# A change to a kernel

A Trainium2 kernel in Tile. Each change is traced through the code before it is run; then its result is given, and at the end why.

## The inputs

From the reference program:

~~~python
D_MODEL = 1024
BATCH = 1
SEQ = 512
DEPTH = 1
R_HEADS = 8
R_HEAD_DIM = 64
R_WIDTH = R_HEADS * R_HEAD_DIM
DECAY_LORA = 64
ICLR_LORA = 64
GATE_LORA = 160
LNX_EPS = 64e-5
R_COLS = 3 * R_WIDTH + DECAY_LORA + ICLR_LORA + GATE_LORA
N_Q_HEADS = 8
N_KV_HEADS = 2
GQA = N_Q_HEADS // N_KV_HEADS
HEAD_DIM = 64
N_WIDTH = N_Q_HEADS * HEAD_DIM
KV_WIDTH = N_KV_HEADS * HEAD_DIM
N_COLS = N_WIDTH + 6 * KV_WIDTH + 3 * N_Q_HEADS
CMP_BLOCK = 32
CMP_STRIDE = 16
CMP_HIDDEN = 256
SEL_BLOCK = 64
SEL_TOPK = 16
WINDOW = 512
Q_BLOCK = 128
ROPE_THETA = 500000.0
ROT_DIM = HEAD_DIM // 4
IN_COLS = R_COLS + N_COLS
MIX_WIDTH = R_WIDTH + N_WIDTH
D_FF = ((8 * D_MODEL + 3 * 256 - 1) // (3 * 256)) * 256
NORM_EPS = 1e-6
MASK = -1e30
FORCE = 1e6
kernel_name = "hymba_rwkv7_nsa_hybrid_layer"
~~~

The reference program's inputs, by name, type and shape:

~~~text
x: float32 [1, 512, 1024]
positions: int32 [1, 512]
norm_mix: float32 [1, 1024]
w_in: float32 [1, 1024, 3128]
mu_shift: float32 [1, 1824]
w0: float32 [1, 512]
w2: float32 [1, 64, 512]
a0: float32 [1, 512]
a2: float32 [1, 64, 512]
g2: float32 [1, 160, 512]
k_k: float32 [1, 512]
k_a: float32 [1, 512]
r_k: float32 [1, 8, 64]
lnx_w: float32 [1, 512]
lnx_b: float32 [1, 512]
pe_k: float32 [1, 32, 64]
wk1: float32 [1, 2048, 256]
bk1: float32 [1, 256]
wk2: float32 [1, 256, 64]
pe_v: float32 [1, 32, 64]
wv1: float32 [1, 2048, 256]
bv1: float32 [1, 256]
wv2: float32 [1, 256, 64]
w_out: float32 [1, 1024, 1024]
norm_ffn: float32 [1, 1024]
w_gate: float32 [1, 1024, 2816]
w_up: float32 [1, 1024, 2816]
w_down: float32 [1, 2816, 1024]
norm_final: float32 [1024]
~~~

## The kernel

This version passes the check below. Parts that the changes do not touch are left out, as marked.

~~~python
import math
from contextlib import ExitStack
import concourse.bass as bass
import concourse.tile as tile
from concourse import mybir
from concourse._compat import with_exitstack
F32 = mybir.dt.float32
F32R = mybir.dt.float32r
BF16 = mybir.dt.bfloat16
I32 = mybir.dt.int32
AF = mybir.ActivationFunctionType
OP = mybir.AluOpType
AX = mybir.AxisListType
PSUM = bass.MemoryType.PSUM
S, D = 512, 1024
NT, KB = S // 128, D // 128
RW, NW = 512, 512
RCOLS, INC = 1824, 3128
DFF = 2816
HD = 64
NCH = S // 64
EPS, LNX_EPS = 1e-6, 64e-5
MASK = -1e30
DECAY = math.exp(-0.5)
INV_FREQ = [1.0, 0.1939227432012558, 0.03760603070259094, 0.007292664609849453, 0.0014142135623842478,
            0.00027424818836152554, 5.3182957344688475e-05, 1.0313385246263351e-05]
TWO_PI = 6.283185
def turn_parts(n, bits=12):
    from fractions import Fraction
    pi = Fraction(314159265358979323846264338327950288419716939937510582097494459, 10 ** 62)
    rest, parts, unit = 1 / (2 * pi), [], Fraction(1, 2 ** 14)
    for _ in range(n):
        q = int(rest / unit)
        parts.append(float(q * unit))
        rest -= q * unit
        unit /= 2 ** bits
    return parts
@with_exitstack
def hybrid_layer(ctx: ExitStack, tc: tile.TileContext, x, positions, norm_mix, w_in, mu_shift, w0, w2, a0, a2,
                 g2, k_k, k_a, r_k, lnx_w, lnx_b, pe_k, wk1, bk1, wk2, pe_v, wv1, bv1, wv2, w_out, norm_ffn,
                 w_gate, w_up, w_down, norm_final, out):
    nc = tc.nc
    PE, DVE, ACT, POOL = nc.tensor, nc.vector, nc.scalar, nc.gpsimd
    sb = ctx.enter_context(tc.tile_pool(name="sb", bufs=1))
    pp = ctx.enter_context(tc.tile_pool(name="pp", bufs=1, space=PSUM))
    PS_BUFS = {"mm": 3, "s": 2, "pt": 2, "o": 1}
    def ps(tag, shape=(128, 512), dtype=F32):
        return pp.tile(list(shape), dtype, name="ps_" + tag, tag=tag, bufs=PS_BUFS[tag])
    SB_BUFS = {"L": 4, "b8": 6, "t4": 3, "t2": 5, "t2r": 1, "wraw": 2, "whi": 2, "wlo": 2}
    def st(shape, tag, bufs=1, dtype=F32):
        return sb.tile(list(shape), dtype, name=tag, tag=tag, bufs=SB_BUFS.get(tag, bufs))
    xf = x.rearrange("b s d -> (b s) d")
    of = out.rearrange("b s d -> (b s) d")
    w_in, w_out, w_gate, w_up, w_down = (w.rearrange("l a b -> (l a) b") for w in (w_in, w_out, w_gate, w_up, w_down))
    def bcast_row(v):
        return bass.AP(tensor=v.tensor, offset=v.offset, ap=[[0, 128], [1, D]])
    def load(src, n):
        b = src.shape[0] // 128
        raw = st([128, 2048], "wraw")[:, 0:b * n].rearrange("p (k n) -> p k n", n=n)
        nc.sync.dma_start(raw, src.rearrange("(k p) n -> p k n", p=128))
        return raw
    kvw = RCOLS + NW
    ident = st([128, 128], "ident")
    POOL.memset(ident, 1.0)
    POOL.affine_select(ident, ident, pattern=[[1, 128]], compare_op=OP.is_equal, fill=0.0, base=0, channel_multiplier=-1)
    eps_t = st([128, 2], "eps")
    POOL.memset(eps_t[:, 0:1], EPS)
    POOL.memset(eps_t[:, 1:2], LNX_EPS)
    xt = st([128, NT, D], "L")
    gain = st([128, D], "t4")
    nc.sync.dma_start(xt[:, 0], xf[0:128])
    nc.sync.dma_start(gain, bcast_row(norm_mix))
# ... lines 73 to 75 left out
    raw1 = load(w_in[:, 1536:1792], 256)
    def split(src, hi, lo):
        ACT.activation(hi, src, AF.Copy)
        DVE.tensor_sub(lo, src, hi.bitcast(F32))
    def parts(raw):
        b, n = raw.shape[1:]
        hi = st([128, 2048], "whi", 2, F32R)
        lo = st([128, 2048], "wlo", 2, F32R)
        v = [t[:, 0:b * n].rearrange("p (k n) -> p k n", n=n) for t in (hi, lo)]
        with tc.high_priority():
            for k in range(0, b, max(b // 2, 1)):
                e = k + max(b // 2, 1)
                split(raw[:, k:e], v[0][:, k:e], v[1][:, k:e])
        return v
    def weights(src, n):
        return parts(load(src, n))
    def mm3(o, lh, ll, rh, rl, start, stop):
        PE.matmul(o, lh, rh, start=start, stop=False)
        PE.matmul(o, lh, rl, start=False, stop=False)
        PE.matmul(o, ll, rh, start=False, stop=stop)
    def rstd_of(src, tag):
        junk = st([128, D], "t2", dtype=BF16)
        ss = st([128, 3], tag + "ss", 4)
        ACT.activation(junk, src, AF.Square, accum_out=ss[:, 0:1])
        ACT.activation(ss[:, 1:2], ss[:, 0:1], AF.Sqrt, scale=1.0 / D, bias=eps_t[:, 0:1])
        DVE.reciprocal(ss[:, 2:3], ss[:, 1:2])
        return ss[:, 2:3]
    def norm_transposed(src, gain, hT, lT):
        xn2 = st([128, 2, D], "b8")
        for t in range(NT):
# ... lines 106 to 125 left out
    rows, per, posf4 = scr[0:64, 0:128], scr[0:32, 128:256], scr[0:4, 256:384]
# ... lines 127 to 129 left out
    at = 0
# ... lines 131 to 154 left out
    POOL.affine_select(negb, negb, pattern=[[-1, 128]], compare_op=OP.is_ge, fill=MASK, base=0, channel_multiplier=1)
# ... lines 156 to 166 left out
    POOL.affine_select(cvalid, cvalid, pattern=[[128, NT], [-16, 32]], compare_op=OP.is_ge, fill=0.0, base=-31, channel_multiplier=1)
# ... lines 168 to 188 left out
    pt = ps("pt")
# ... lines 190 to 194 left out
    def col(name, i):
        return cs[:, row0[name] + i:row0[name] + i + 1]
# ... lines 197 to 209 left out
    invf = st([128, 8], "invf")
# ... lines 211 to 214 left out
    POOL.tensor_scalar(y_, ang, 4097.0, None, op0=OP.mult)
# ... lines 216 to 219 left out
    def mod(v, magic):
        POOL.tensor_scalar(z_, v, magic, None, op0=OP.add)
        POOL.tensor_scalar(t_, z_, -magic, None, op0=OP.add)
        POOL.tensor_sub(v, v, t_)
    ONE = 1.5 * 2.0 ** 23
# ... lines 225 to 233 left out
    POOL.tensor_scalar(cosf, acc, 0.25, None, op0=OP.add)
    mod(cosf, ONE)
    rope = st([128, 2, 5, 16], "rope")
# ... lines 237 to 244 left out
    def proj_tile(w, c0, m=128):
        p = ps("mm")
        for k in range(KB):
            mm3(p[0:m], w[0][:, k, c0:c0 + m], w[1][:, k, c0:c0 + m], xh[:, k], xl[:, k], k == 0, k == KB - 1)
        return p
    def proj_tok(w, t):
        n = w[0].shape[2]
        p = ps("mm")
        sl = slice(t * 128, (t + 1) * 128)
        for k in range(KB):
            mm3(p[:, 0:n], xh[:, k, sl], xl[:, k, sl], w[0][:, k], w[1][:, k], k == 0, k == KB - 1)
        return p[:, 0:n]
    def mix(p, j, o, m=128):
        tm = st([128, S + 1], "t2")
        POOL.memset(tm[0:m, 0:1], 0.0)
        ACT.activation(tm[0:m, 1:S + 1], p[0:m], AF.Copy, scale=cs[0:m, j:j + 1])
        DVE.scalar_tensor_tensor(o, p[0:m], omu[0:m, j:j + 1], tm[0:m, 0:S], op0=OP.mult, op1=OP.add)
    def rotate(o, src, tab, n, scale=1.0):
        m = src.shape[0]
        ACT.activation(o[:, :, 16:64], src[:, :, 16:64], AF.Copy, scale=scale)
        ta = st([128, 8, 16], "rot", 2)[0:m, 0:n]
        tb = st([128, 8, 16], "rot", 2)[0:m, 0:n]
        cosv, sinv = tab
        DVE.tensor_mul(ta, src[:, :, 0:16], cosv[:, None, :].to_broadcast([m, n, 16]))
        for a in (0, 8):
            DVE.tensor_mul(tb[:, :, a:a + 8], src[:, :, 8 - a:16 - a], sinv[:, None, a:a + 8].to_broadcast([m, n, 8]))
        POOL.tensor_add(o[:, :, 0:16], ta, tb)
    def ch(v):
        return v.rearrange("p (c t) -> p c t", t=64)
    T = {}
# ... lines 275 to 303 left out
        T.update(cum=sig, ah=ah, gl=gl)
    def job_tail(w):
# ... lines 306 to 310 left out
        gates = st([128, NT, 24], "gates")
        p = ps("pt")
# ... lines 313 to 315 left out
        T.update(gt=gt, gates=gates)
# ... lines 317 to 322 left out
        dend = st([128, 4, NCH], "dend")
        DVE.tensor_copy(dend, ep[:, :, :, 64])
        T.update(ep=ep, em=em, dend=dend)
    def head_rows(src, i, tag):
        p = ps(tag, (128, NT, 2))
        for t in range(NT):
            PE.matmul(p[:, t], src[:, t * 128:t * 128 + 128], ones2[:, 0:128:64], start=True, stop=True)
        return p
    def job_k(half):
        def f(w):
            if half == 0:
                T["rar"] = st([128, 4, 2, S], "L")
                T["tb"] = st([128, 2, 4, S], "L")
                T["rk"] = st([128, 4, S], "b8")
                T["rb"] = st([128, 4, S], "b8")
            ep, em, ah = T["ep"], T["em"], T["ah"]
            for j in range(2):
                i = half * 2 + j
                kx, sq, kn, tk = (T["tb"][:, i % 2, n] for n in range(4))
                mix(proj_tile(w, j * 128), 4 + i, kx)
                ACT.activation(sq, kx, AF.Square, scale=col("k_k", i))
                p = head_rows(sq, i, "s")
                rn = st([128, NT, 2], "rn", 2)
                DVE.tensor_scalar(rn, p, 1e-24, None, op0=OP.max)
                ACT.activation(rn, rn, AF.Sqrt)
                DVE.reciprocal(rn, rn)
                rx = sq.rearrange("p (t q d) -> p t q d", t=NT, q=2)
                ACT.activation(rx, rn[:, :, :, None].to_broadcast([128, NT, 2, 64]), AF.Copy)
                p = ps("s")
                for t in range(NT):
                    PE.transpose(p[:, t * 128:t * 128 + 128], rx[:, t].rearrange("p q d -> p (q d)"), ident)
                DVE.scalar_tensor_tensor(kn, kx, col("k_k", i), p, op0=OP.mult, op1=OP.mult)
                DVE.tensor_mul(ch(T["rar"][:, i, 0]), ch(kn), ep[:, i, :, 0:64])
                bt = sq
                DVE.scalar_tensor_tensor(bt, kn, -1.0, ah[:, i], op0=OP.mult, op1=OP.mult)
                DVE.tensor_mul(T["rb"][:, i], bt, em[:, i])
                POOL.tensor_scalar(tk, ah[:, i], col("k_a", i), oka[:, i:i + 1], op0=OP.mult, op1=OP.add)
                POOL.tensor_mul(tk, tk, kx)
                POOL.tensor_mul(T["rk"][:, i], tk, em[:, i])
        return f
    def job_r(half):
        def f(w):
            for j in range(2):
                i = half * 2 + j
                rx = st([128, S], "t2")
                mix(proj_tile(w, j * 128), i, rx)
                DVE.tensor_mul(ch(T["rar"][:, i, 1]), ch(rx), T["ep"][:, i, :, 1:65])
            if half == 1:
                solve()
        return f
    def solve():
        rar, rb = T["rar"], T["rb"]
        abc = st([128, NT, 8, 2, 64], "L")
        for t in range(NT):
            for par in range(2):
                p = ps("s", (128, 4, 128))
                q = slice(par * 64, par * 64 + 64)
                for i in range(4):
                    for c in range(2):
                        s0 = t * 128 + c * 64
                        PE.matmul(p[c * 64:c * 64 + 64, i], rb[q, i, s0:s0 + 64], rar[q, i, :, s0:s0 + 64], start=True, stop=True)
                DVE.tensor_mul(abc[:, t].rearrange("p (i q) a s -> p i q (a s)", q=2)[:, :, par], p,
                               amask.rearrange("p a s -> p (a s)")[:, None, :].to_broadcast([128, 4, 128]))
        blk = st([128, 32, 32], "t4")
        for q in range(4):
            nc.sync.dma_start(dblk[32 * q:32 * q + 32].rearrange("m s t -> s m t"),
                              abc[32 * q:32 * q + 32].rearrange("p t h a s -> p (t h) a s")[:, :, 0, 32 * (q % 2):32 * (q % 2) + 32])
        nc.sync.dma_start(blk, dblk)
        inv = st([128, 32, 32], "t4")
        POOL.memset(inv, 0.0)
        invd = inv.rearrange("p a b -> p (a b)")
        POOL.memset(bass.AP(tensor=invd.tensor, offset=invd.offset, ap=[list(invd.ap[0]), [33, 32]]), 1.0)
        tsol = st([128, 256], "t2")
        for s in range(31):
            n = 31 - s
            tv = tsol[:, 0:(s + 1) * n].rearrange("p (a b) -> p a b", b=n)
            DVE.tensor_mul(tv, inv[:, 0:s + 1, s:s + 1].to_broadcast([128, s + 1, n]),
                           blk[:, s:s + 1, s + 1:32].to_broadcast([128, s + 1, n]))
            DVE.tensor_add(inv[:, 0:s + 1, s + 1:32], inv[:, 0:s + 1, s + 1:32], tv)
        nc.sync.dma_start(dinv, inv)
        T["abc"] = abc
    def job_v(half):
        def f(w):
            if half == 0:
                T["rv"] = st([128, 4, S], "b8")
            for j in range(2):
                i = half * 2 + j
                mix(proj_tile(w, j * 128), 8 + i, T["rv"][:, i])
        return f
    def job_kv(b):
        def f(w):
            if b == 0:
                kvtok = st([128, 2, NT, 2, 2, 64], "b8")
                T["ktok"], T["vtok"] = kvtok[:, 0], kvtok[:, 1]
            for t in range(NT):
                p = proj_tok(w, t).rearrange("p (h d) -> p h d", d=64)
                for o, h0 in ((T["ktok"], 0), (T["vtok"], 2)):
                    rotate(o[:, t, b], p[:, h0:h0 + 2], (rope[:, 0, t], rope[:, 1, t]), 2)
        return f
    def job_q(half):
        def f(w):
            if half == 0:
                T["qtok"] = st([128, NT, 8, 64], "b8")
            for t in range(NT):
                p = proj_tok(w, t).rearrange("p (h d) -> p h d", d=64)
                rotate(T["qtok"][:, t, half * 4:half * 4 + 4], p, (ropeq[:, 0, t], ropeq[:, 1, t]), 4, 0.125)
        return f
    dr = ctx.enter_context(tc.tile_pool(name="dr", bufs=1, space=bass.MemoryType.DRAM))
    dblk = dr.tile([128, 32, 32], F32, name="dblk")
    dinv = dr.tile([128, 32, 32], F32, name="dinv")
    def cols(c0, n=256):
        return lambda: load(w_in[:, c0:c0 + n], n)
    def load_tail():
        raw = st([128, 2048], "wraw")[:, 0:448].rearrange("p (k n) -> p k n", n=56)
        nc.sync.dma_start(raw[:, :, 0:32], w_in[:, 1792:1824].rearrange("(k p) n -> p k n", p=128))
        nc.sync.dma_start(raw[:, :, 32:56], w_in[:, 3104:3128].rearrange("(k p) n -> p k n", p=128))
        return raw
    jobs = [(None, job_cmp), (None, job_lat), (load_tail, job_tail),
            (cols(512), job_k(0)), (cols(768), job_k(1)), (cols(0), job_r(0)), (cols(256), job_r(1)),
            (cols(1024), job_v(0)), (cols(1280), job_v(1)),
# ... lines 443 to 445 left out
    for n, (_, f) in enumerate(jobs):
        if n + 2 < len(jobs):
            raws.append(jobs[n + 2][0]())
        wn = parts(raws.pop(0)) if n + 1 < len(jobs) else None
        f(w)
        w = wn
    xk = T["xk"]
    hidT = st([128, 2, 2, 64], "hidT")
    for a, (w1, b1) in enumerate(((wk1, "bk1"), (wv1, "bv1"))):
        win = st([128, 16, 2, 32], "t4")
        POOL.memset(win[:, :, :, 31], 0.0)
        for j in range(16):
            DVE.tensor_scalar(win[:, j, :, 0:31], xk[:, a, :, j:j + 241:8], pet[:, a, j:j + 1], None, op0=OP.add)
        w1m = w1.rearrange("l a b -> (l a) b")
        ph = [ps("s"), ps("s")]
# ... lines 461 to 472 left out
    for u in range(2):
        PE.matmul(p[0:64, 0:64], hidT[:, 0, u], wc2[:, 0, u], start=u == 0, stop=u == 1)
    kct = st([64, 1, 64], "t2")
    rotate(kct, p[0:64, 0:64].rearrange("p (h d) -> p h d", h=1), (rope[0:64, 0, 4], rope[0:64, 1, 4]), 1)
    vcb = st([128, 2, 4, 64], "lora")
    POOL.memset(vcb, 0.0)
    for g in range(2):
        p = ps("s")
        rep = st([128, 2, 4, 32], "t2")
        ACT.activation(rep, hidT[:, 1, :, None, g * 32:g * 32 + 32].to_broadcast([128, 2, 4, 32]), AF.Copy)
        for u in range(2):
            PE.matmul(p[:, 0:64], rep[:, u].rearrange("p a n -> p (a n)"), wc2[:, 1, u], start=u == 0, stop=u == 1)
        for h in range(4):
            DVE.tensor_copy(vcb[h * 32:h * 32 + 32, g, h], p[h * 32:h * 32 + 32, 0:64])
    rar, abc, rb, rk_, rv, dend, gl, gt = (T[n] for n in ("rar", "abc", "rb", "rk", "rv", "dend", "gl", "gt"))
    akd = st([128, 8, 2, 128], "whi")
    rbx = st([128, 2, 8, 128], "whi")
    ybz = st([128, 2, 8, 128], "wlo")
    ybd, az = ybz[:, 0], ybz[:, 1]
    P = az
    qt2 = st([128, 2048], "wlo")
    Q = qt2[:, 0:1024].rearrange("p (h n) -> p h n", h=8)
    tmpA, tmpB = (qt2[:, 1024 + 512 * i:1536 + 512 * i].rearrange("p (i s) -> p i s", i=4) for i in range(2))
    wuv = st([128, 2048], "wraw")
    WU = wuv[:, 0:1024].rearrange("p (h n) -> p h n", h=8)
    vt, bt = (wuv[:, 1024 + 512 * i:1536 + 512 * i].rearrange("p (h n) -> p h n", h=8) for i in range(2))
    krys = st([128, 4, 512], "wraw")
    kt = krys[:, 0].rearrange("p (h n) -> p h n", h=8)
    rh, yh, ys = (krys[:, i].rearrange("p (i s) -> p i s", i=4) for i in (1, 2, 3))
    mst = st([128, 2, 4, 64], "smask")
    for z in (akd, rbx, ybd):
        POOL.memset(z, 0.0)
    rbd, b12 = rbx[:, 0], rbx[:, 1]
    yr = st([128, 4, S], "b8")
    M = None
    for t in range(NT):
        tl = slice(t * 128, t * 128 + 128)
        for q in range(4):
            nc.sync.dma_start(ybd[32 * q:32 * q + 32, :, 32 * q:32 * q + 32],
                              dinv[32 * q + t * 8:32 * q + t * 8 + 8].rearrange("h r s -> r h s"))
        for c in range(2):
            cr = slice(c * 64, c * 64 + 64)
            ACT.activation(rbd[cr, :, cr], abc[cr, t, :, 1], AF.Copy)
            ACT.activation(b12[c * 64:c * 64 + 32, :, c * 64 + 32:c * 64 + 64], abc[c * 64:c * 64 + 32, t, :, 0, 32:64], AF.Copy)
        for par in range(2):
            p = ps("mm", (128, 4, 128))
            q = slice(par * 64, par * 64 + 64)
            for i in range(4):
                for c in range(2):
                    s0 = t * 128 + c * 64
                    PE.matmul(p[c * 64:c * 64 + 64, i], rk_[q, i, s0:s0 + 64], rar[q, i, :, s0:s0 + 64], start=True, stop=True)
            for c in range(2):
                cr = slice(c * 64, c * 64 + 64)
                DVE.tensor_mul(akd.rearrange("p (i q) a s -> p i q a s", q=2)[cr, :, par, :, cr], p[cr].rearrange("p i (a s) -> p i a s", a=2),
                               amask[cr, None].to_broadcast([64, 4, 2, 64]))
        dv = dend[:, :, 2 * t:2 * t + 2, None].to_broadcast([128, 4, 2, 64])
        def scaled(src, o):
            DVE.tensor_mul(o.rearrange("p i (c s) -> p i c s", c=2), src[:, :, tl].rearrange("p i (c s) -> p i c s", c=2), dv)
            return o
        for src, o in ((rar[:, :, 0, tl], az[:, :, 0:64]), (rv[:, :, tl], vt), (scaled(rb, tmpA), bt), (scaled(rk_, tmpB), kt)):
            p = ps("mm", (128, 4, 128))
            for i in range(4):
                PE.transpose(p[:, i], src[:, i], ident)
            pv = p.rearrange("p i (q d) -> p (i q) d", q=2)
            if o is vt:
                vs = st([128, 8], "vs", 2)
                DVE.tensor_reduce(vs, pv, axis=AX.X, op=OP.add)
                DVE.scalar_tensor_tensor(o, vs[:, :, None].to_broadcast([128, 8, 64]), -1.0 / 64, pv, op0=OP.mult, op1=OP.add)
            else:
                ACT.activation(o, pv, AF.Copy)
        p = ps("mm", (128, 8, 64))
        for h in range(8):
            PE.matmul(p[:, h], akd[:, h, 0], vt[:, h], start=True, stop=True)
        ACT.activation(az[:, :, 64:128], p, AF.Copy)
        for l, r, o in ((ybd, az, Q), (b12, Q, P), (ybd, P, WU)):
            for h0 in (0, 4):
                p = ps("mm", (128, 4, 128))
                for h in range(4):
                    PE.matmul(p[:, h], l[:, h0 + h], r[:, h0 + h], start=True, stop=True)
                if o is WU:
                    DVE.tensor_add(o[:, h0:h0 + 4], p, Q[:, h0:h0 + 4])
                else:
                    ACT.activation(o[:, h0:h0 + 4], p, AF.Copy)
        p = ps("mm", (128, 4, 128))
        for h in range(8):
            i, q = h // 2, slice((h % 2) * 64, (h % 2) * 64 + 64)
            PE.matmul(p[q, i], WU[:, h, 0:64], rbd[:, h], start=True, stop=True)
        DVE.tensor_add(rh, p, rar[:, :, 1, tl])
        p = ps("mm", (128, 4, 128))
        for h in range(8):
            i, q = h // 2, slice((h % 2) * 64, (h % 2) * 64 + 64)
            PE.matmul(p[q, i], vt[:, h], akd[:, h, 1], start=True, stop=False)
            PE.matmul(p[q, i], WU[:, h, 64:128], rbd[:, h], start=False, stop=True)
        ACT.activation(yh, p, AF.Copy)
        for c in range(2):
            cg = 2 * t + c
            cr = slice(c * 64, c * 64 + 64)
            p = ps("mm", (128, 2, 4, 64))
            for h in range(8):
                i, q = h // 2, slice((h % 2) * 64, (h % 2) * 64 + 64)
                PE.matmul(p[q, 0, i], WU[cr, h, 0:64], bt[cr, h], start=True, stop=True)
                PE.matmul(p[q, 1, i], bt[cr, h], WU[cr, h, 64:128], start=True, stop=False)
                PE.matmul(p[q, 1, i], kt[cr, h], vt[cr, h], start=False, stop=True)
            pg = st([128, 2, 4, 64], "t2r", 1)
            phi, gam = pg[:, 0], (pg[:, 1] if M is not None else mst[:, 0])
            POOL.tensor_mul(phi, ident2[:, None, :].to_broadcast([128, 4, 64]), dend[:, :, cg:cg + 1].to_broadcast([128, 4, 64]))
            DVE.tensor_add(phi, phi, p[:, 0])
            ACT.activation(gam, p[:, 1], AF.Copy)
            if M is not None:
                for par in range(2):
                    q = slice(par * 64, par * 64 + 64)
                    py = ps("mm", (128, 4, 64))
                    for i in range(4):
                        PE.matmul(py[q, i], M[q, i], rh[q, i, cr], start=True, stop=True)
                    DVE.tensor_add(ys[q, :, cr], py[q], yh[q, :, cr])
                Mn = mst[:, cg % 2]
                for par in range(2):
                    q = slice(par * 64, par * 64 + 64)
                    pm = ps("mm", (128, 4, 64))
                    for i in range(4):
                        PE.matmul(pm[q, i], phi[q, i], M[q, i], start=True, stop=True)
                    DVE.tensor_add(Mn[q], pm[q], gam[q])
                M = Mn
            else:
                DVE.tensor_copy(ys[:, :, cr], yh[:, :, cr])
                M = gam
        ACT.activation(tmpA, ys, AF.Square)
        p = ps("mm", (128, 4, 2))
        for i in range(4):
            PE.matmul(p[:, i], tmpA[:, i], ones2[:, 0:128:64], start=True, stop=True)
        rn = st([128, NT, 2], "rn", 2)
        ACT.activation(rn, p, AF.Sqrt, scale=1.0 / 64, bias=eps_t[:, 1:2])
        DVE.reciprocal(rn, rn)
        p = ps("mm", (128, 4, 128))
        ACT.activation(tmpA.rearrange("p i (q d) -> p i q d", q=2), rn[:, :, :, None].to_broadcast([128, NT, 2, 64]), AF.Copy)
        for i in range(4):
            PE.transpose(p[:, i], tmpA[:, i], ident)
        yc = yr[:, :, tl]
        DVE.tensor_mul(yc, ys, p)
        for i in range(4):
            DVE.scalar_tensor_tensor(tmpB[:, i], rar[:, i, 1, tl], col("r_k", i), rk_[:, i, tl], op0=OP.mult, op1=OP.mult)
        p = ps("mm", (128, 4, 128))
        PE.matmul(p, ones2, tmpB, start=True, stop=True)
        DVE.tensor_mul(tmpB, p, rv[:, :, tl])
        def cb(name):
            return cs[:, row0[name]:row0[name] + 4, None].to_broadcast([128, 4, 128])
        DVE.tensor_mul(yc, yc, cb("lnx_w"))
        POOL.tensor_add(tmpB, tmpB, cb("lnx_b"))
        DVE.tensor_add(yc, yc, tmpB)
        p = ps("mm", (128, 4, 128))
        for i in range(4):
            PE.matmul(p[:, i], g2a[:, i * 128:i * 128 + 128], gl[:, tl], start=True, stop=False)
            PE.matmul(p[:, i], g2b[:, i * 128:i * 128 + 128], gt[0:32, tl], start=False, stop=True)
        DVE.tensor_mul(yc, yc, p)
    qtok, ktok, vtok, gates = (T[n] for n in ("qtok", "ktok", "vtok", "gates"))
    qT = st([128, 8, S], "L", dtype=F32R)
    kA = st([128, 2, 2, 2, S], "L", dtype=F32R)
    kcA = st([128, 2, 64], "kcA", dtype=F32R)
    kc2 = st([64, 4, 64], "t2", dtype=F32R)
    for a in range(2):
        ACT.activation(kc2[:, a], kct[:, 0], AF.Copy)
    for a in range(2):
        DVE.tensor_sub(kc2[:, 2 + a], kct[:, 0], kc2[:, 0].bitcast(F32))
    p = ps("s")
    for a in range(2):
        PE.transpose(p[:, a * 64:a * 64 + 64], kc2[:, 2 * a:2 * a + 2].rearrange("p a d -> p (a d)").bitcast(F32), ident[0:64, 0:64])
    ACT.activation(kcA, p[:, 0:128].rearrange("p (a n) -> p a n", a=2), AF.Copy)
    for t in range(NT):
        q2 = st([128, 8, 2, 64], "t4", 1, F32R)
        qs = qtok[:, t]
        ACT.activation(q2[:, :, 0], qs, AF.Copy)
        DVE.tensor_sub(q2[:, :, 1], qs, q2[:, :, 0].bitcast(F32))
        for h0 in (0, 4):
            p = ps("s", (128, 4, 128))
            for h in range(4):
                PE.transpose(p[:, h], q2[:, h0 + h].rearrange("p a d -> p (a d)").bitcast(F32), ident)
            ACT.activation(qT[:, h0:h0 + 4, t * 128:t * 128 + 128], p, AF.Copy)
        k2 = st([128, 4, 4, 64], "t4", 1, F32R)
        ks = ktok[:, t].rearrange("p b g d -> p (b g) d")
        for a in range(2):
            ACT.activation(k2[:, :, a], ks, AF.Copy)
        for a in range(2):
            DVE.tensor_sub(k2[:, :, 2 + a], ks, k2[:, :, 0].bitcast(F32))
        for a in range(2):
            p = ps("s", (128, 4, 128))
            for h in range(4):
                PE.transpose(p[:, h], k2[:, h, 2 * a:2 * a + 2].rearrange("p a d -> p (a d)").bitcast(F32), ident)
            ACT.activation(kA[:, :, :, a, t * 128:t * 128 + 128].rearrange("p b g s -> p (b g) s"), p, AF.Copy)
    yn = st([128, 4, S], "b8")
    for t in range(NT):
        n = (t + 1) * 128
        ql = slice(t * 128, t * 128 + 128)
        gv = gates[:, t].rearrange("p (h b) -> p b h", b=3)
        yt = st([128, 8, 64], "t2")
        for b in range(3):
            den = st([128, 8], "den", 2)
            po = ps("o", (128, 8, 64))
            if b == 0:
                pc = ps("s", (128, 8, 32))
                for h in range(8):
                    g = h // 4
                    for a in range(2):
                        PE.matmul(pc[:, h], qT[:, h, ql], kcA[:, a, g * 32:g * 32 + 32], start=a == 0, stop=a == 1)
                sc = st([128, 8, 32], "t2")
                mx = st([128, 8], "mx", 2)
                DVE.tensor_add(sc, pc, cneg[:, t, None, :].to_broadcast([128, 8, 32]))
                DVE.tensor_reduce(mx, sc, axis=AX.X, op=OP.max)
                DVE.tensor_sub(sc, sc, mx[:, :, None].to_broadcast([128, 8, 32]))
                ACT.activation(sc, sc, AF.Exp)
                DVE.tensor_reduce(den, sc, axis=AX.X, op=OP.add)
                POOL.tensor_mul(sc, sc, cvalid[:, t, None, :].to_broadcast([128, 8, 32]))
                p = ps("pt", (128, 2, 128))
                for g in range(2):
                    PE.transpose(p[:, g], sc[:, g * 4:g * 4 + 4].rearrange("p h n -> p (h n)"), ident)
                pcT = st([128, 2, 128], "t2")
                ACT.activation(pcT, p, AF.Copy)
                for g in range(2):
                    PE.matmul(po[:, g * 4:g * 4 + 4], pcT[:, g], vcb[:, g].rearrange("p h d -> p (h d)"), start=True, stop=True)
            else:
                for h in range(8):
                    g = h // 4
                    pS = ps("s")
                    for a in range(2):
                        PE.matmul(pS[:, 0:n], qT[:, h, ql], kA[:, b - 1, g, a, 0:n], start=a == 0, stop=False)
                    PE.matmul(pS[:, t * 128:n], identb, negb, start=False, stop=True)
                    m = st([128, 1], "m", 8)
                    DVE.tensor_reduce(m, pS[:, 0:n], axis=AX.X, op=OP.max, negate=True)
                    prt = st([128, 2, S], "t4")
                    pr, pTs = prt[:, 0], prt[:, 1]
                    ACT.activation(pr[:, 0:n], pS[:, 0:n], AF.Exp, bias=m, accum_out=den[:, h:h + 1])
                    pT = ps("pt")
                    for j in range(t + 1):
                        PE.transpose(pT[:, j * 128:j * 128 + 128], pr[:, j * 128:j * 128 + 128], ident)
                    if h % 2:
                        DVE.tensor_copy(pTs[:, 0:n], pT[:, 0:n])
                    else:
                        ACT.activation(pTs[:, 0:n], pT[:, 0:n], AF.Copy)
                    for j in range(t + 1):
                        PE.matmul(po[:, h], pTs[:, j * 128:j * 128 + 128], vtok[:, j, b - 1, g], start=j == 0, stop=j == t)
            coef = st([128, 8], "coef", 2)
            DVE.reciprocal(coef, den)
            DVE.tensor_mul(coef, coef, gv[:, b])
            cv = coef[:, :, None].to_broadcast([128, 8, 64])
            if b == 0:
                DVE.tensor_mul(yt, po, cv)
            else:
                y2 = st([128, 8, 64], "t2")
                DVE.tensor_mul(y2, po, cv)
                POOL.tensor_add(yt, yt, y2)
        p = ps("pt", (128, 4, 128))
        for k in range(4):
            PE.transpose(p[:, k], yt[:, 2 * k:2 * k + 2].rearrange("p h d -> p (h d)"), ident)
        ACT.activation(yn[:, :, ql], p, AF.Copy)
    x2 = st([128, NT, D], "L")
    nc.sync.dma_start(x2, xf.rearrange("(t p) d -> p t d", p=128))
    gain2 = st([128, D], "t4")
    nc.sync.dma_start(gain2, bcast_row(norm_ffn))
    ORDER = ["s", "s", "pt", "pt", "o", "mm", "mm", "mm"]
    def accumulate(hi, lo, w, blocks):
        banks = [ps(o) for o in ORDER]
        for k0 in range(0, blocks, 2):
            wh, wl = weights(w[k0 * 128:k0 * 128 + 256], D)
            for t in range(NT):
                for f in range(2):
                    for k in range(2):
                        a, b = hi(k0 + k, t), lo(k0 + k, t)
                        mm3(banks[t * 2 + f], a, b, wh[:, k, f * 512:f * 512 + 512], wl[:, k, f * 512:f * 512 + 512],
                            k0 + k == 0, k0 + k == blocks - 1)
        return banks
    def jit(src):
        done = {}
        def part(j):
            def f(k, t):
                if k not in done:
                    done[k] = (st([128, S], "t2", dtype=F32R), st([128, S], "t2", dtype=F32R))
                    split(src(k), *done[k])
                return done[k][j][:, t * 128:t * 128 + 128]
            return f
        return part(0), part(1)
    banks = accumulate(*jit(lambda k: (yr if k < 4 else yn)[:, k % 4]), w_out, 8)
    for t in range(NT):
        for f in range(2):
            sl = slice(f * 512, f * 512 + 512)
            DVE.tensor_add(x2[:, t, sl], banks[t * 2 + f], x2[:, t, sl])
    fh = st([128, KB, S], "L", dtype=F32R)
    fl = st([128, KB, S], "L", dtype=F32R)
    for _ in norm_transposed(lambda t: x2[:, t], gain2, fh, fl):
        pass
    NF = DFF // 128
    hid = []
    for f in range(0, NF, 4):
        h4 = st([128, 4, S], "b8")
        hid += [h4[:, i] for i in range(4)]
    for f0 in range(0, NF, 2):
        pg = []
        gw = weights(w_gate[:, f0 * 128:f0 * 128 + 256], 256)
        uw = weights(w_up[:, f0 * 128:f0 * 128 + 256], 256)
        for j in range(2):
            pr_ = []
            for (wh, wl), tag in ((gw, "mm"), (uw, "o")):
                p = ps(tag)
                for k in range(KB):
                    mm3(p, wh[:, k, j * 128:j * 128 + 128], wl[:, k, j * 128:j * 128 + 128], fh[:, k], fl[:, k], k == 0, k == KB - 1)
                pr_.append(p)
            sg = st([128, S], "t2")
            ACT.activation(sg, pr_[0], AF.Silu)
            DVE.tensor_mul(hid[f0 + j], sg, pr_[1])
    banks = accumulate(*jit(lambda k: hid[k]), w_down, NF)
    gain3 = st([128, D], "t4")
    nc.sync.dma_start(gain3, bcast_row(norm_final))
    o2 = st([128, 2, D], "b8")
    for t in range(NT):
        for f in range(2):
            sl = slice(f * 512, f * 512 + 512)
            DVE.tensor_add(x2[:, t, sl], banks[t * 2 + f], x2[:, t, sl])
        r = rstd_of(x2[:, t], "f")
# ... lines 789 to 791 left out
_INS = ['x', 'positions', 'norm_mix', 'w_in', 'mu_shift', 'w0', 'w2', 'a0', 'a2', 'g2', 'k_k', 'k_a', 'r_k', 'lnx_w',
        'lnx_b', 'pe_k', 'wk1', 'bk1', 'wk2', 'pe_v', 'wv1', 'bv1', 'wv2', 'w_out', 'norm_ffn', 'w_gate', 'w_up',
        'w_down', 'norm_final']
def kernel(**inputs):
# ... lines 796 to 802 left out
    for name in _INS:
        a = _np.ascontiguousarray(inputs[name])
        arrays[f"in_{name}_dram"] = a
        args.append(nc.dram_tensor(f"in_{name}_dram", a.shape, _mybir.dt.from_np(a.dtype), kind="ExternalInput").ap())
    args.append(nc.dram_tensor("out_0_dram", (1, S, D), F32, kind="ExternalOutput").ap())
# ... lines 808 to 812 left out
~~~

## The check

Each version is built for the chip and then run in the instruction-level simulator with its race detector on. The run must end, and the outputs must be finite and agree with the reference within bounds. A version can fail by a data race, a semaphore race, a deadlock, NaN or inf, wrong values, a read of memory that it has not written, or a refusal by the build. The simulator fills memory that was never written with NaN and refuses most reads of bytes that still belong to an earlier tile. Tile gives a tile its slot at its first write; tiles of one tag take their slots in the order in which the code first writes them, while other ready work may be reordered; a deadlock over slots is found when the kernel is built. The race detector takes semaphore waits and drains, with what follows from them, as order. Queue order serves between TensorE's matmuls and transposes, except in the row-tile case below; on another engine it does not order a compute instruction's write after an earlier compute instruction's read, whatever the distance. It also counts as data races, when nothing orders them, two engines on one PSUM bank and 32-partition quadrant, reads included; two matmuls from different row tiles of one tiling mode into one bank and quadrant; and two Pool instructions in which different Q7 cores both read or both write the same 16 partitions, the cores being counted from each operand's start partition. A wait on an engine's compute instruction covers its earlier compute instructions. Most reads of SBUF or PSUM bytes last written under another tensor's name are refused, padding included.

## Change 1, to the kernel above

~~~diff
--- before.py
+++ after.py
@@ -43,10 +43,10 @@
     PE, DVE, ACT, POOL = nc.tensor, nc.vector, nc.scalar, nc.gpsimd
     sb = ctx.enter_context(tc.tile_pool(name="sb", bufs=1))
     pp = ctx.enter_context(tc.tile_pool(name="pp", bufs=1, space=PSUM))
-    PS_BUFS = {"mm": 3, "s": 2, "pt": 2, "o": 1}
+    PS_BUFS = {"mm": 3, "b": 1, "s": 2, "pt": 1, "o": 1}
     def ps(tag, shape=(128, 512), dtype=F32):
         return pp.tile(list(shape), dtype, name="ps_" + tag, tag=tag, bufs=PS_BUFS[tag])
-    SB_BUFS = {"L": 4, "b8": 6, "t4": 3, "t2": 5, "t2r": 1, "wraw": 2, "whi": 2, "wlo": 2}
+    SB_BUFS = {"L": 4, "b8": 6, "t4": 3, "t2": 3, "wraw": 2, "whi": 2, "wlo": 2}
     def st(shape, tag, bufs=1, dtype=F32):
         return sb.tile(list(shape), dtype, name=tag, tag=tag, bufs=SB_BUFS.get(tag, bufs))
     xf = x.rearrange("b s d -> (b s) d")
@@ -400,6 +400,8 @@
                            blk[:, s:s + 1, s + 1:32].to_broadcast([128, s + 1, n]))
             DVE.tensor_add(inv[:, 0:s + 1, s + 1:32], inv[:, 0:s + 1, s + 1:32], tv)
         nc.sync.dma_start(dinv, inv)
+        for i in range(4):
+            POOL.tensor_mul(ch(rb[:, i]), ch(rb[:, i]), T["dend"][:, i, :, None].to_broadcast([128, NCH, 64]))
         T["abc"] = abc
     def job_v(half):
         def f(w):
@@ -412,12 +414,26 @@
     def job_kv(b):
         def f(w):
             if b == 0:
-                kvtok = st([128, 2, NT, 2, 2, 64], "b8")
-                T["ktok"], T["vtok"] = kvtok[:, 0], kvtok[:, 1]
+                T["kA"] = st([128, 2, 2, S], "b8", dtype=F32R)
+                T["kB"] = st([128, 2, S], "kB", dtype=F32R)
+                vp = st([128, 2, 1024], "b8")
+                T["vtok"] = vp[:, 0].rearrange("p (t b g d) -> p t b g d", t=NT, b=2, g=2)
+                T["pg"] = vp[:, 1].rearrange("p (c a i d) -> p c a i d", c=2, a=2, i=4)
             for t in range(NT):
+                tl = slice(t * 128, t * 128 + 128)
                 p = proj_tok(w, t).rearrange("p (h d) -> p h d", d=64)
-                for o, h0 in ((T["ktok"], 0), (T["vtok"], 2)):
-                    rotate(o[:, t, b], p[:, h0:h0 + 2], (rope[:, 0, t], rope[:, 1, t]), 2)
+                kt = st([128, 2, 64], "kt", 2)
+                for o, h0 in ((kt, 0), (T["vtok"][:, t, b], 2)):
+                    rotate(o, p[:, h0:h0 + 2], (rope[:, 0, t], rope[:, 1, t]), 2)
+                k2 = st([128, 3, 2, 64], "t2", dtype=F32R)
+                for a in range(2):
+                    ACT.activation(k2[:, 0:2, a], kt, AF.Copy)
+                DVE.tensor_sub(k2[:, 2], kt, k2[:, 0:2, 0].bitcast(F32))
+                p = ps("s", (128, 4, 128))
+                for h in range(3):
+                    PE.transpose(p[:, h], k2[:, h].rearrange("p a d -> p (a d)").bitcast(F32), ident)
+                ACT.activation(T["kA"][:, b, :, tl], p[:, 0:2], AF.Copy)
+                ACT.activation(T["kB"][:, b, tl], p[:, 2], AF.Copy)
         return f
     def job_q(half):
         def f(w):
@@ -492,20 +508,23 @@
     P = az
     qt2 = st([128, 2048], "wlo")
     Q = qt2[:, 0:1024].rearrange("p (h n) -> p h n", h=8)
-    tmpA, tmpB = (qt2[:, 1024 + 512 * i:1536 + 512 * i].rearrange("p (i s) -> p i s", i=4) for i in range(2))
+    sk, rh0 = (qt2[:, 1024 + 512 * i:1536 + 512 * i].rearrange("p (i s) -> p i s", i=4) for i in range(2))
     wuv = st([128, 2048], "wraw")
     WU = wuv[:, 0:1024].rearrange("p (h n) -> p h n", h=8)
     vt, bt = (wuv[:, 1024 + 512 * i:1536 + 512 * i].rearrange("p (h n) -> p h n", h=8) for i in range(2))
     krys = st([128, 4, 512], "wraw")
     kt = krys[:, 0].rearrange("p (h n) -> p h n", h=8)
-    rh, yh, ys = (krys[:, i].rearrange("p (i s) -> p i s", i=4) for i in (1, 2, 3))
+    tmpA, tmpB, rh1 = (krys[:, i].rearrange("p (i s) -> p i s", i=4) for i in (1, 2, 3))
+    rhs = rh0, rh1
     mst = st([128, 2, 4, 64], "smask")
     for z in (akd, rbx, ybd):
         POOL.memset(z, 0.0)
     rbd, b12 = rbx[:, 0], rbx[:, 1]
-    yr = st([128, 4, S], "b8")
-    M = None
-    for t in range(NT):
+    yrn = st([128, 2, 4, S], "L")
+    yr, yn = yrn[:, 0], yrn[:, 1]
+    pgt = [[[T["pg"][:, c, a] for c in range(2)] for a in range(2)],
+           [[yn[:, :, 256 + a * 128 + c * 64:320 + a * 128 + c * 64] for c in range(2)] for a in range(2)]]
+    def stage_a(t):
         tl = slice(t * 128, t * 128 + 128)
         for q in range(4):
             nc.sync.dma_start(ybd[32 * q:32 * q + 32, :, 32 * q:32 * q + 32],
@@ -526,10 +545,8 @@
                 DVE.tensor_mul(akd.rearrange("p (i q) a s -> p i q a s", q=2)[cr, :, par, :, cr], p[cr].rearrange("p i (a s) -> p i a s", a=2),
                                amask[cr, None].to_broadcast([64, 4, 2, 64]))
         dv = dend[:, :, 2 * t:2 * t + 2, None].to_broadcast([128, 4, 2, 64])
-        def scaled(src, o):
-            DVE.tensor_mul(o.rearrange("p i (c s) -> p i c s", c=2), src[:, :, tl].rearrange("p i (c s) -> p i c s", c=2), dv)
-            return o
-        for src, o in ((rar[:, :, 0, tl], az[:, :, 0:64]), (rv[:, :, tl], vt), (scaled(rb, tmpA), bt), (scaled(rk_, tmpB), kt)):
+        DVE.tensor_mul(sk.rearrange("p i (c s) -> p i c s", c=2), rk_[:, :, tl].rearrange("p i (c s) -> p i c s", c=2), dv)
+        for src, o in ((rar[:, :, 0, tl], az[:, :, 0:64]), (rv[:, :, tl], vt), (rb[:, :, tl], bt), (sk, kt)):
             p = ps("mm", (128, 4, 128))
             for i in range(4):
                 PE.transpose(p[:, i], src[:, i], ident)
@@ -557,13 +574,15 @@
         for h in range(8):
             i, q = h // 2, slice((h % 2) * 64, (h % 2) * 64 + 64)
             PE.matmul(p[q, i], WU[:, h, 0:64], rbd[:, h], start=True, stop=True)
+        rh = rhs[t % 2]
         DVE.tensor_add(rh, p, rar[:, :, 1, tl])
         p = ps("mm", (128, 4, 128))
         for h in range(8):
             i, q = h // 2, slice((h % 2) * 64, (h % 2) * 64 + 64)
             PE.matmul(p[q, i], vt[:, h], akd[:, h, 1], start=True, stop=False)
             PE.matmul(p[q, i], WU[:, h, 64:128], rbd[:, h], start=False, stop=True)
-        ACT.activation(yh, p, AF.Copy)
+        ACT.activation(yr[:, :, tl], p, AF.Copy)
+        pgs = pgt[t % 2]
         for c in range(2):
             cg = 2 * t + c
             cr = slice(c * 64, c * 64 + 64)
@@ -573,45 +592,52 @@
                 PE.matmul(p[q, 0, i], WU[cr, h, 0:64], bt[cr, h], start=True, stop=True)
                 PE.matmul(p[q, 1, i], bt[cr, h], WU[cr, h, 64:128], start=True, stop=False)
                 PE.matmul(p[q, 1, i], kt[cr, h], vt[cr, h], start=False, stop=True)
-            pg = st([128, 2, 4, 64], "t2r", 1)
-            phi, gam = pg[:, 0], (pg[:, 1] if M is not None else mst[:, 0])
+            phi, gam = pgs[0][c], pgs[1][c]
             POOL.tensor_mul(phi, ident2[:, None, :].to_broadcast([128, 4, 64]), dend[:, :, cg:cg + 1].to_broadcast([128, 4, 64]))
             DVE.tensor_add(phi, phi, p[:, 0])
             ACT.activation(gam, p[:, 1], AF.Copy)
-            if M is not None:
-                for par in range(2):
-                    q = slice(par * 64, par * 64 + 64)
-                    py = ps("mm", (128, 4, 64))
-                    for i in range(4):
-                        PE.matmul(py[q, i], M[q, i], rh[q, i, cr], start=True, stop=True)
-                    DVE.tensor_add(ys[q, :, cr], py[q], yh[q, :, cr])
-                Mn = mst[:, cg % 2]
-                for par in range(2):
-                    q = slice(par * 64, par * 64 + 64)
-                    pm = ps("mm", (128, 4, 64))
-                    for i in range(4):
-                        PE.matmul(pm[q, i], phi[q, i], M[q, i], start=True, stop=True)
-                    DVE.tensor_add(Mn[q], pm[q], gam[q])
-                M = Mn
-            else:
-                DVE.tensor_copy(ys[:, :, cr], yh[:, :, cr])
-                M = gam
+        return rh, pgs
+    def stage_b(t, rh, pgs, M):
+        tl = slice(t * 128, t * 128 + 128)
+        ys = yr[:, :, tl]
+        for c in range(2):
+            cg = 2 * t + c
+            cr = slice(c * 64, c * 64 + 64)
+            phi, gam = pgs[0][c], pgs[1][c]
+            if M is None:
+                M = mst[:, 0]
+                ACT.activation(M, gam, AF.Copy)
+                continue
+            Mn = mst[:, cg % 2]
+            for par in range(2):
+                q = slice(par * 64, par * 64 + 64)
+                pm = ps("b", (128, 4, 64))
+                for i in range(4):
+                    PE.matmul(pm[q, i], phi[q, i], M[q, i], start=True, stop=True)
+                DVE.tensor_add(Mn[q], pm[q], gam[q])
+            for par in range(2):
+                q = slice(par * 64, par * 64 + 64)
+                py = ps("b", (128, 4, 64))
+                for i in range(4):
+                    PE.matmul(py[q, i], M[q, i], rh[q, i, cr], start=True, stop=True)
+                DVE.tensor_add(ys[q, :, cr], py[q], ys[q, :, cr])
+            M = Mn
         ACT.activation(tmpA, ys, AF.Square)
-        p = ps("mm", (128, 4, 2))
+        p = ps("b", (128, 4, 2))
         for i in range(4):
             PE.matmul(p[:, i], tmpA[:, i], ones2[:, 0:128:64], start=True, stop=True)
         rn = st([128, NT, 2], "rn", 2)
         ACT.activation(rn, p, AF.Sqrt, scale=1.0 / 64, bias=eps_t[:, 1:2])
         DVE.reciprocal(rn, rn)
-        p = ps("mm", (128, 4, 128))
+        p = ps("b", (128, 4, 128))
         ACT.activation(tmpA.rearrange("p i (q d) -> p i q d", q=2), rn[:, :, :, None].to_broadcast([128, NT, 2, 64]), AF.Copy)
         for i in range(4):
             PE.transpose(p[:, i], tmpA[:, i], ident)
-        yc = yr[:, :, tl]
+        yc = ys
         DVE.tensor_mul(yc, ys, p)
         for i in range(4):
             DVE.scalar_tensor_tensor(tmpB[:, i], rar[:, i, 1, tl], col("r_k", i), rk_[:, i, tl], op0=OP.mult, op1=OP.mult)
-        p = ps("mm", (128, 4, 128))
+        p = ps("b", (128, 4, 128))
         PE.matmul(p, ones2, tmpB, start=True, stop=True)
         DVE.tensor_mul(tmpB, p, rv[:, :, tl])
         def cb(name):
@@ -619,14 +645,22 @@
         DVE.tensor_mul(yc, yc, cb("lnx_w"))
         POOL.tensor_add(tmpB, tmpB, cb("lnx_b"))
         DVE.tensor_add(yc, yc, tmpB)
-        p = ps("mm", (128, 4, 128))
+        p = ps("b", (128, 4, 128))
         for i in range(4):
             PE.matmul(p[:, i], g2a[:, i * 128:i * 128 + 128], gl[:, tl], start=True, stop=False)
             PE.matmul(p[:, i], g2b[:, i * 128:i * 128 + 128], gt[0:32, tl], start=False, stop=True)
         DVE.tensor_mul(yc, yc, p)
-    qtok, ktok, vtok, gates = (T[n] for n in ("qtok", "ktok", "vtok", "gates"))
+        return M
+    M = None
+    prev = None
+    for t in range(NT):
+        cur = stage_a(t)
+        if prev is not None:
+            M = stage_b(t - 1, *prev, M)
+        prev = cur
+    stage_b(NT - 1, *prev, M)
+    qtok, vtok, gates, kA, kB = (T[n] for n in ("qtok", "vtok", "gates", "kA", "kB"))
     qT = st([128, 8, S], "L", dtype=F32R)
-    kA = st([128, 2, 2, 2, S], "L", dtype=F32R)
     kcA = st([128, 2, 64], "kcA", dtype=F32R)
     kc2 = st([64, 4, 64], "t2", dtype=F32R)
     for a in range(2):
@@ -639,26 +673,14 @@
     ACT.activation(kcA, p[:, 0:128].rearrange("p (a n) -> p a n", a=2), AF.Copy)
     for t in range(NT):
         q2 = st([128, 8, 2, 64], "t4", 1, F32R)
-        qs = qtok[:, t]
-        ACT.activation(q2[:, :, 0], qs, AF.Copy)
-        DVE.tensor_sub(q2[:, :, 1], qs, q2[:, :, 0].bitcast(F32))
-        for h0 in (0, 4):
+        for g in range(2):
+            hs = slice(g * 4, g * 4 + 4)
+            ACT.activation(q2[:, hs, g], qtok[:, t, hs], AF.Copy)
+            DVE.tensor_sub(q2[:, hs, 1 - g], qtok[:, t, hs], q2[:, hs, g].bitcast(F32))
             p = ps("s", (128, 4, 128))
             for h in range(4):
-                PE.transpose(p[:, h], q2[:, h0 + h].rearrange("p a d -> p (a d)").bitcast(F32), ident)
-            ACT.activation(qT[:, h0:h0 + 4, t * 128:t * 128 + 128], p, AF.Copy)
-        k2 = st([128, 4, 4, 64], "t4", 1, F32R)
-        ks = ktok[:, t].rearrange("p b g d -> p (b g) d")
-        for a in range(2):
-            ACT.activation(k2[:, :, a], ks, AF.Copy)
-        for a in range(2):
-            DVE.tensor_sub(k2[:, :, 2 + a], ks, k2[:, :, 0].bitcast(F32))
-        for a in range(2):
-            p = ps("s", (128, 4, 128))
-            for h in range(4):
-                PE.transpose(p[:, h], k2[:, h, 2 * a:2 * a + 2].rearrange("p a d -> p (a d)").bitcast(F32), ident)
-            ACT.activation(kA[:, :, :, a, t * 128:t * 128 + 128].rearrange("p b g s -> p (b g) s"), p, AF.Copy)
-    yn = st([128, 4, S], "b8")
+                PE.transpose(p[:, h], q2[:, g * 4 + h].rearrange("p a d -> p (a d)").bitcast(F32), ident)
+            ACT.activation(qT[:, hs, t * 128:t * 128 + 128], p, AF.Copy)
     for t in range(NT):
         n = (t + 1) * 128
         ql = slice(t * 128, t * 128 + 128)
@@ -671,8 +693,9 @@
                 pc = ps("s", (128, 8, 32))
                 for h in range(8):
                     g = h // 4
-                    for a in range(2):
-                        PE.matmul(pc[:, h], qT[:, h, ql], kcA[:, a, g * 32:g * 32 + 32], start=a == 0, stop=a == 1)
+                    gs = slice(g * 64, g * 64 + 64)
+                    PE.matmul(pc[:, h], qT[:, h, ql], kcA[:, 0, g * 32:g * 32 + 32], start=True, stop=False)
+                    PE.matmul(pc[:, h], qT[gs, h, ql], kcA[gs, 1, g * 32:g * 32 + 32], start=False, stop=True)
                 sc = st([128, 8, 32], "t2")
                 mx = st([128, 8], "mx", 2)
                 DVE.tensor_add(sc, pc, cneg[:, t, None, :].to_broadcast([128, 8, 32]))
@@ -692,8 +715,9 @@
                 for h in range(8):
                     g = h // 4
                     pS = ps("s")
-                    for a in range(2):
-                        PE.matmul(pS[:, 0:n], qT[:, h, ql], kA[:, b - 1, g, a, 0:n], start=a == 0, stop=False)
+                    gs = slice(g * 64, g * 64 + 64)
+                    PE.matmul(pS[:, 0:n], qT[:, h, ql], kA[:, b - 1, g, 0:n], start=True, stop=False)
+                    PE.matmul(pS[:, 0:n], qT[gs, h, ql], kB[gs, b - 1, 0:n], start=False, stop=False)
                     PE.matmul(pS[:, t * 128:n], identb, negb, start=False, stop=True)
                     m = st([128, 1], "m", 8)
                     DVE.tensor_reduce(m, pS[:, 0:n], axis=AX.X, op=OP.max, negate=True)
@@ -727,7 +751,7 @@
     nc.sync.dma_start(x2, xf.rearrange("(t p) d -> p t d", p=128))
     gain2 = st([128, D], "t4")
     nc.sync.dma_start(gain2, bcast_row(norm_ffn))
-    ORDER = ["s", "s", "pt", "pt", "o", "mm", "mm", "mm"]
+    ORDER = ["s", "s", "pt", "o", "b", "mm", "mm", "mm"]
     def accumulate(hi, lo, w, blocks):
         banks = [ps(o) for o in ORDER]
         for k0 in range(0, blocks, 2):
@@ -740,13 +764,14 @@
                             k0 + k == 0, k0 + k == blocks - 1)
         return banks
     def jit(src):
+        ring = st([128, 4, 2, S], "L", dtype=F32R)
         done = {}
         def part(j):
             def f(k, t):
                 if k not in done:
-                    done[k] = (st([128, S], "t2", dtype=F32R), st([128, S], "t2", dtype=F32R))
-                    split(src(k), *done[k])
-                return done[k][j][:, t * 128:t * 128 + 128]
+                    done[k] = ring[:, k % 4]
+                    split(src(k), done[k][:, 0], done[k][:, 1])
+                return done[k][:, j, t * 128:t * 128 + 128]
             return f
         return part(0), part(1)
     banks = accumulate(*jit(lambda k: (yr if k < 4 else yn)[:, k % 4]), w_out, 8)
~~~

### Trace

1. Hunks in order.
- PSUM tags: new "b" with 1 slot, "pt" 2→1. SBUF: "t2" 5→3, "t2r" gone.
- `solve`: `rb` is scaled in place by `dend` on Pool.
- `job_kv`: new `kA` ("b8"), `kB`, `vp` ("b8", holding `vtok` and `pg`), `kt`, `k2` ("t2"), and transposes through "s".
- RWKV buffers: `sk`, `rh0` in `qt2`; `tmpA`, `tmpB`, `rh1` in `krys`; `yr`, `yn` in one "L" tile `yrn`; `pgt[1]` aliases `yn`.
- The loop is split into `stage_a` ("mm") and `stage_b` ("b"), run one tile apart.
- `q2` hi/lo order depends on `g`; the old `k2`/`kA` block is removed.
- Score matmuls: one 128-row matmul plus one 64-row matmul on `gs`.
- `ORDER` takes "b"; `jit` uses an "L" tile `ring`.

2. PSUM banks: 3+1+2+1+1 = 8, and `ORDER` takes s×2, pt, o, b, mm×3, matching each count. In the printed code every "pt" tile is read out before the next is written. The `pt` at line 189 and the one in `job_tail` are used in lines left out.

3. "t2" with 3 slots. Compressed branch: `yt` is created first but first written at `DVE.tensor_mul(yt, po, cv)`, after `sc` and `pcT`; then `yt` and `y2` are live. `kct` is live from `rotate` to `kc2`, with `rep` twice in between: at most three. `job_r`: `rx` and `tm`. `solve`: `tsol`. These fit. `job_cmp`, `job_lat`, `job_tail` and `norm_transposed` are partly left out, so their counts cannot be formed.

4. "L" with 4 slots, 16 KiB each (`yrn` 2·4·512·4 = 16384 B, `ring` 4·2·512·4 = 16384 B).
- `xt` ends in the norm. The tags of `xh`, `xl` are set in lines left out.
- Printed tiles during the jobs: `rar`, `tb`, `abc`; `tb` ends with `job_k(1)`.
- RWKV: `rar`, `abc`, `yrn`, then `qT` as the fourth.
- Output projection: `yrn`, `x2`, `ring`, with `qT` finished after attention and `rar`, `abc` after RWKV.
- FFN: `x2`, `fh`, `fl`; the second `ring` is the fourth.
No printed point needs five.

5. "b8" with 6 slots, its new tiles 8 KiB each (`kA` 2·2·512·4, `vp` 2·1024·4). Live through RWKV: `rk`, `rb`, `rv`, `kA`, `vp`, `qtok` = 6. The old code held `rk`, `rb`, `rv`, `kvtok`, `qtok`, `yr`, also 6, but `yr` arrived after the jobs. Whether `xk` or another tile carries "b8" during the jobs is in lines left out. `hid`: 22 blocks in 6 tiles, with `yr`, `yn` no longer in the tag. SBUF change: −2×2080 B, −2 KiB, +4 KiB `kB`, +1 KiB `kt`, a small net fall.

6. In-place `rb`: does a reader need the unscaled value? Only the matmuls in `solve` read it unscaled, and they are traced before the Pool write, a write-after-read that Tile guards with a wait. The Pool operands `rb[:, i]` and `dend[:, i]` start at partition 0, so each core keeps its 16 partitions. `bt` then takes `rb[:, :, tl]`, the value `scaled(rb, tmpA)` gave.

7. `job_kv` layout. `k2[:, 0:2, a]` is indexed (g, a): `k2[:,0]` = [hi g0 | hi g0], `k2[:,1]` = [hi g1 | hi g1], `k2[:,2]` = [lo g0 | lo g1]. After the transposes, `kA[:, b, g]` holds hi in both halves, and `kB[gs, b]` holds lo of group g. For g=0 `q2` = [hi | lo]; for g=1 [lo | hi], so `qT[gs]` is always q-hi. The score is qh·kh + ql·kh + qh·kl; only the lo·lo term is dropped, as in `mm3`. `kcA[:, 1]` holds lo in both halves, so `kcA[gs, 1]` is right. `p[:, 3]` is never read. `rotate` writes columns 0:16 and 16:64 of `kt`.

8. Pipeline buffers. `stage_a(t)` writes `rhs[t%2]`, `pgt[t%2]`; `stage_b(t-1)` reads the other parity; `stage_a(t+1)` comes after it. `pgt[1]` spans `yn` columns 256..512 (a=0,c=0: 256:320; a=1,c=1: 448:512), fully written before it is read, under the tile `yrn`. Attention overwrites them at t=2,3, after `stage_b(3)` in trace order. State: cg=0 sets `mst[:,0]` = gam; cg=1 writes `mst[:,1]` and `py` still reads the old `M`; cg=2 writes `mst[:,0]`. `ys` starts as the old `yh` and is added in place. `stage_b` reads nothing that `stage_a` overwrites: `rar`, `rk_`, `rv`, `gl`, `gt` are fixed. `ring[:, k % 4]`: k=4 rewrites slot 0 after the k0=0 matmuls in trace order.

9. Row tiles in "b". `pm` for par=0 uses rows 0–63, par=1 rows 64–127, both in the single "b" bank. They are different tiles, the second waits for the release after the DVE read, and the outputs `pm[q]` lie in different quadrants. Closed by the release.

10. Row tiles in `pS`. `pS = ps("s")` is allocated per head, so it holds one full-array matmul, one 64-row matmul and the mask matmul. h=3 (rows 0–63) and h=4 (rows 64–127) land in different tiles; a reused slot follows the release after the Exp read. One row tile per tile, so no pair of the forbidden kind.

11. Row tiles in `pc`. `pc = ps("s", (128, 8, 32))` is allocated once for all eight heads: 8·32·4 = 1 KiB, one bank. `PE.matmul(pc[:, h], qT[gs, h, ql], kcA[gs, 1, ...])` reads partitions 0–63 for h=0..3 and 64–127 for h=4..7. The Trainium skill, "TensorE: Matmul & The Clock Gate", says the row position follows where the operands start in SBUF, so these are two row tiles of the same 64-row mode. Both have M=128 and write all four quadrants of that bank. Does anything order h=3's 64-row matmul before h=4's? Between them is only h=4's full matmul, on the same queue. All operands (`qT[:, :, ql]`, `kcA`) may wait on ACT, which says nothing about the completion of h=3's matmul; `pc` is first read after h=7. The columns differ (96:128 against 128:160), and Tile gives two TensorE instructions queue order only, which the check does not accept across row tiles. The Trainium skill, "PSUM — Partial Sum Buffer", states that different row tiles cannot use one bank at once and that software must synchronise them. No printed line adds a wait or a separate tile. This is met at t=0, b=0. The accumulation itself is sound: each head's `start=True` clears the bank's bits only after the previous head's group has ended.

12. Ranking. A slot deadlock at build would come first, but steps 2–5 show none in printed lines; the tighter "t2", "pt" and "b8" counts rest partly on omitted code. The row-tile pair in `pc` is in the printed lines and is present on every schedule. The intervening full-array matmul is the only thing that might count as order, and it carries no wait. The forecast is a reported PSUM race in the compressed branch.

Verdict before the run: it fails with a data race (chance of passing: 24 in 100).

### Result

The version failed with a data race.

~~~text
PsumBankConflict: PSUM bank conflict (core 0): PE WRITE(ps_s_3300) and the earlier PE WRITE(ps_s_3300) both use PSUM bank 0, partitions 0-31, and nothing orders them: the earlier instruction is PE instruction #1781 and engine PE is only synchronized with PE instructions through #1709. PSUM collision: two Tensor Engine matmuls from different row tiles (stationary operands at SBUF partitions 0 and 64, tiling mode 64x128) write the same PSUM bank quadrant (partitions 0-127 and 0-127) without ordering. The PE array runs different row tiles of one tiling mode concurrently; on trn2 this is NRT error 1004 (PSUM_COLLISION) at 4 or more fp32 columns per matmul and silently wrong sums at 1-2 columns.
Prior Instruction I-3308 :  PE Matmult out=[dt.float32@ps_s_3300_set+96:[[256, 128], [1, 32]]] in=[dt.float32r@kcA_3219_set+64:[[128, 64], [1, 32]], dt.float32r@L_3218_set+1536:[[4096, 64], [1, 128]]] start_tensor_calc=False stop_tensor_calc=True tile_size=(64, 128) tile_position=(0, 0) 
Current Instruction I-3310 :  PE Matmult out=[dt.float32@ps_s_3300_set+128:[[256, 128], [1, 32]]] in=[dt.float32r@kcA_3219_set+8288:[[128, 64], [1, 32]], dt.float32r@L_3218_set+264192:[[4096, 64], [1, 128]]] start_tensor_calc=False stop_tensor_calc=True tile_size=(64, 128) tile_position=(64, 0) 
~~~

## Trying a fix

Step 11 found this fault. In `ps_s_3300`, I-3308 is head 3 (offset 96, stationary partitions 0-63) and I-3310 is head 4 (offset 128, partitions 64-127). PE #1781 lies beyond the synchronized #1709. Each group needs its own PSUM tile, which keeps the 64-row matmuls.

~~~diff
--- before.py
+++ after.py
@@ -691,13 +691,14 @@
             po = ps("o", (128, 8, 64))
             if b == 0:
-                pc = ps("s", (128, 8, 32))
-                for h in range(8):
-                    g = h // 4
-                    gs = slice(g * 64, g * 64 + 64)
-                    PE.matmul(pc[:, h], qT[:, h, ql], kcA[:, 0, g * 32:g * 32 + 32], start=True, stop=False)
-                    PE.matmul(pc[:, h], qT[gs, h, ql], kcA[gs, 1, g * 32:g * 32 + 32], start=False, stop=True)
                 sc = st([128, 8, 32], "t2")
                 mx = st([128, 8], "mx", 2)
-                DVE.tensor_add(sc, pc, cneg[:, t, None, :].to_broadcast([128, 8, 32]))
+                for g in range(2):
+                    pc = ps("s", (128, 4, 32))
+                    gs = slice(g * 64, g * 64 + 64)
+                    for j in range(4):
+                        h = g * 4 + j
+                        PE.matmul(pc[:, j], qT[:, h, ql], kcA[:, 0, g * 32:g * 32 + 32], start=True, stop=False)
+                        PE.matmul(pc[:, j], qT[gs, h, ql], kcA[gs, 1, g * 32:g * 32 + 32], start=False, stop=True)
+                    DVE.tensor_add(sc[:, g * 4:g * 4 + 4], pc, cneg[:, t, None, :].to_broadcast([128, 4, 32]))
                 DVE.tensor_reduce(mx, sc, axis=AX.X, op=OP.max)
                 DVE.tensor_sub(sc, sc, mx[:, :, None].to_broadcast([128, 8, 32]))
~~~

Heads 0-3 and 4-7 now write separate tiles, each with one row tile. Two live tiles occupy different banks, and reuse waits for the DVE read. The `s` tag has two slots, each tile has its own following add, and `sc` keeps its place in `t2`, so a slot deadlock is unlikely. `pS` already has one tile per head. The main risk is a later fault in attention or the output projection that this race hid. Chance of passing: 86 in 100.

The patched version passed the check.

The run confirms that one `pc` tile per group removes the reported pair and that no second fault shows in the check; the patched version was not run on a chip. The patch cures the fault and keeps the 64-row matmuls. It writes two "s" tiles per compressed branch instead of one, and splits one DVE add in two. "Each group needs its own PSUM tile" is too strong: full-array matmuls into one `pc` would also remove the row tiles.

## Why change 1 failed

The rule is in the message and in the Trainium skill, "PSUM — Partial Sum Buffer", which agree: different row tiles of one tiling mode may not write one bank and quadrant unsynchronised. Before the change, both matmuls of each head took the full `qT[:, h, ql]`, so `pc` held no row tile and queue order was enough.

Whether a full-array matmul in between separates the pair was not run on a chip.

The trace in hindsight. Step 11 decided it and named the reported pair.

One sentence of step 8 is false: "`stage_b` reads nothing that `stage_a` overwrites". It reads `rh`, `phi` and `gam`, which `stage_a` rewrites two tiles later; the `t % 2` parity and trace order, given earlier in that step, protect them.

Steps 2 to 5 rested partly on left-out lines. The failing version built and ran, and the patched version, which keeps the slot counts and writes one more "s" tile per compressed branch, passed, so neither has a slot deadlock. The doubt in step 12 is settled for the checker: the full matmul in between does not count as order. The trace named no second fault.

To carry over. When a change slices a matmul's operands to a partition range that moves with a loop index, list the start partitions of all such matmuls into each PSUM tile. Two row positions of one tiling mode that write one bank and quadrant need separate tiles, or a wait or an explicit drain between them, since queue order does not cover them.
